# A change to a kernel

A Trainium2 kernel in Tile for eight cores. Each change is traced through the code before it is run; then its result is given, and at the end why.

## The inputs

From the reference program:

~~~python
D_MODEL = 1024
BATCH = 1
SEQ = 256
DEPTH = 2
GRID_W = 64
CTX_LEN = 256
N_MIXERS = 3
N_MOD = 6
EPS = 1e-6
S5_GROUP = 16
S5_GROUPS = D_MODEL // S5_GROUP
S5_STATE = 64
N_DIRS = 2
DT_MIN = 1e-3
DT_MAX = 1e-1
POOL_WINDOWS = (2, 4, 8, 16)
POOL_GROUPS = len(POOL_WINDOWS)
POOL_WIDTH = D_MODEL // POOL_GROUPS
FNET_GROUPS = 4
FNET_WIDTH = D_MODEL // FNET_GROUPS
D_FF = 2816
N_EXPERTS = 8
TOP_K = 2
D_FF_EXPERT = 3584
N_S5_LAYERS = (DEPTH - 1) // N_MIXERS + 1
N_POOL_LAYERS = (DEPTH - 2) // N_MIXERS + 1
N_FNET_LAYERS = (DEPTH - 3) // N_MIXERS + 1
N_DENSE_LAYERS = (DEPTH + 1) // 2
N_MOE_LAYERS = DEPTH // 2
kernel_name = "hybrid_s5_pool_fourier_moe_dit"
~~~

The reference program's inputs, by name, type and shape, before any split over the cores:

~~~text
x: bfloat16 [1, 256, 1024]
c: bfloat16 [1, 1024]
ctx: bfloat16 [1, 256, 1024]
c_ctx: bfloat16 [1024]
ada_w: bfloat16 [2, 1024, 6144]
ada_b: bfloat16 [2, 6144]
norm_mix: bfloat16 [2, 1024]
norm_ffn: bfloat16 [2, 1024]
norm_final: bfloat16 [1024]
s5_lambda_re: bfloat16 [1, 2, 64, 64]
s5_lambda_im: bfloat16 [1, 2, 64, 64]
s5_log_step: bfloat16 [1, 2, 64]
s5_b_re: bfloat16 [1, 2, 64, 64, 16]
s5_b_im: bfloat16 [1, 2, 64, 64, 16]
s5_c_re: bfloat16 [1, 2, 64, 16, 64]
s5_c_im: bfloat16 [1, 2, 64, 16, 64]
s5_d: bfloat16 [1, 1024]
s5_glu_w: bfloat16 [1, 1024, 1024]
s5_glu_b: bfloat16 [1, 1024]
pool_w: bfloat16 [1, 4, 256, 256]
pool_b: bfloat16 [1, 1024]
pool_scale: bfloat16 [1, 1024]
fnet_w: bfloat16 [0, 1024, 1024]
fnet_b: bfloat16 [0, 1024]
ffn_w_gate: bfloat16 [1, 1024, 2816]
ffn_w_up: bfloat16 [1, 1024, 2816]
ffn_w_down: bfloat16 [1, 2816, 1024]
moe_router: bfloat16 [1, 1024, 8]
moe_w_gate: bfloat16 [1, 8, 1024, 3584]
moe_w_up: bfloat16 [1, 8, 1024, 3584]
moe_w_down: bfloat16 [1, 8, 3584, 1024]
~~~

## The kernel

This version passes the check below. Parts that the changes do not touch are left out, as marked.

~~~python
import contextlib
import numpy as np
import ml_dtypes
import concourse.bass as bass
from concourse import mybir
DBG = None
BF = mybir.dt.bfloat16
F32 = mybir.dt.float32
ALU = mybir.AluOpType
ACTF = mybir.ActivationFunctionType
S3 = ("core_a", "core_b", "hbm")
EPS = 1e-6
def input_shard_spec():
    g = (None, None, S3)
    return {
        "s5_lambda_re": g + (None,),
        "s5_lambda_im": g + (None,),
        "s5_log_step": g,
        "s5_b_re": g + (None, None),
        "s5_b_im": g + (None, None),
        "s5_c_re": g + (None, None),
        "s5_c_im": g + (None, None),
        "s5_d": (None, S3),
        "s5_glu_w": (None, None, S3),
        "s5_glu_b": (None, S3),
        "ffn_w_gate": (None, None, S3),
        "ffn_w_up": (None, None, S3),
        "ffn_w_down": (None, S3, None),
        "moe_w_gate": (None, S3, None, None),
        "moe_w_up": (None, S3, None, None),
        "moe_w_down": (None, S3, None, None),
    }
def _consts():
    kk = np.tile(np.concatenate([7.0 - np.arange(8), [1.0, 8.0, 0.5], 8.0 * np.arange(64)]), (128, 1))
    kk[64:, 0:8] = np.arange(8)
    f32 = np.ascontiguousarray(kk.astype(np.float32))
    iota = np.tile(np.arange(256), (128, 1))
    ident = np.eye(128)
    sel = np.zeros((128, 2, 64))
    for blk in range(2):
        for c in range(32):
            for sh in range(2):
                sel[blk * 64 + c * 2 + sh, sh, blk * 32 + c] = 1
    pools = []
    for win in (2, 4, 8, 16):
        m = np.zeros((64, 64))
        for t in range(64):
            lo, hi = max(t - win // 2, 0), min(t + win // 2, 64)
            m[t, lo:hi] = 1.0 / (hi - lo)
            m[t, t] -= 1.0
        b = np.zeros((128, 128))
        b[:64, :64] = m.T
        b[64:, 64:] = m.T
        pools.append(b)
    tri = np.triu(np.ones((128, 128)), 1)
    ones = np.ones((128, 128))
    raw = np.zeros((128, 152), dtype=ml_dtypes.bfloat16)
    raw[:, 0:150] = f32.view(ml_dtypes.bfloat16)
    bf = np.concatenate([ident, sel.reshape(128, 128)] + pools + [tri, ones, iota], axis=1).astype(ml_dtypes.bfloat16)
    bf = np.concatenate([raw, bf], axis=1)
    shift = np.zeros((128, 480))
    for k in range(128):
        shift[k, k + 112] = 1
        shift[k, 352 + 112 + k % 16] = 1
    return np.ascontiguousarray(bf), shift.astype(ml_dtypes.bfloat16)
def kernel(tc, ins, outs):
    nc = tc.nc
    V, A, PL, T, SP = nc.vector, nc.scalar, nc.gpsimd, nc.tensor, nc.sync
    out = outs[0]
    dep = mybir.DependencyInfo(mybir.DependencyClass.Sync, mybir.DependencyReason.DATA)
    def after(i, m):
        tc.add_manual_dep(i.ins, m.ins.name, dep, reason="pace")
        return i
    def dump(name, ap):
        if DBG is None:
            return
        t = nc.dram_tensor("dbg_" + name, list(ap.shape), ap.dtype, kind="Internal")
        DBG[name] = "dbg_" + name
        SP.dma_start(out=t[:] if len(ap.shape) == 1 else t[:], in_=ap)
    pid_sp = SP.partition_id()
    pid_v = V.partition_id()
    pid_p = PL.partition_id()
    cb_np, cs_np = _consts()
    cb_d = nc.inline_tensor(cb_np, name="cst_bf16")
    m4_d = nc.inline_tensor(np.ascontiguousarray(np.tile(np.eye(32), (4, 4)).astype(np.float32)), name="cst_m4")
# ... lines 86 to 93 left out
    ):
        def psa(shape=(128, 512), dt=F32):
            return PSA.tile(list(shape), dt, name="pa", tag="pa")
        def psb(shape=(128, 1024), dt=F32):
            return PSB.tile(list(shape), dt, name="pb", tag="pb")
        cur = {"A": 57344, "B": 114688, "G": 43008, "W": 28672}
        def ralloc(reg, shape, dt, name):
            n = int(np.prod(shape[1:])) * (4 if dt == F32 else 2)
            t = R.tile(list(shape), dt, name=name, tag=name, offset=cur[reg])
            cur[reg] += (n + 31) // 32 * 32
            lim = {"A": 114688, "B": 172032, "G": 57344, "W": 43008}[reg]
            assert cur[reg] <= lim, (name, cur[reg])
            return t
        def ct(shape, dt, name, off):
            return C.tile(list(shape), dt, name=name, tag=name, offset=off)
        def pt(shape, dt, name):
            return P.tile(list(shape), dt, name=name, tag=name)
        RB0 = RBP.tile([128, 2048], BF, name="RB0")
        RB1 = RBP.tile([128, 2048], BF, name="RB1")
        adag = RBP.tile([128, 8, 18], F32, name="adag")
# ... lines 114 to 116 left out
        iota = cb[:, 1024:1280]
        ident = cb[:, 0:128]
        sel = cb[:, 128:256].rearrange("p (s c) -> p s c", s=2)
        poolm = cb[:, 256:768].rearrange("p (w c) -> p w c", w=4)
        tri = cb[:, 768:896]
        ones = cb[:, 896:1024]
        es = contextlib.ExitStack()
        cc = es.enter_context(tc.collective(replica_groups=[list(range(8))], shared_outs=[RB0[:], RB1[:], adag[:]], sems=11))
        def ag(dst, src, i, pat, rearr=False):
            kw = {"rearrange": pat} if rearr else {"repeat": pat}
            inc = cc.remote_dma_broadcast_einops(dst, src, remote_sem=cc.sems[i], **kw)
            return cc.wait_inc(cc.sems[i], inc, acquire=[dst])
        ccol = pt([128, 2, 8], BF, "ccol")
        lam = ralloc("G", [8, 2, 128], BF, "lam")
# ... lines 131 to 141 left out
        SP.dma_start(out=lst[:], in_=ins["s5_log_step"][0].rearrange("d g -> g d"))
        SP.dma_start(out=lam[:, 0, :].rearrange("g (d p) -> g d p", d=2), in_=ins["s5_lambda_re"][0].rearrange("d g p -> g d p"))
        SP.dma_start(out=lam[:, 1, :].rearrange("g (d p) -> g d p", d=2), in_=ins["s5_lambda_im"][0].rearrange("d g p -> g d p"))
        A.dma_start(out=cball[:, 0:280], in_=cb_d[:, 0:280])
        A.activation(dum2[:], mhalf[:], ACTF.Exp)
        SP.dma_start(out=ccol[:, 0, :], in_=ins["c_ctx"][:].rearrange("(p k) -> p k", k=8))
        SP.dma_start(out=ccol[:, 1, :], in_=ins["c"][0].rearrange("(p k) -> p k", k=8))
        X = ralloc("B", [128, 4, 1024], BF, "X")
# ... lines 150 to 152 left out
        SP.dma_start(out=X[64:128], in_=ins["x"][0].rearrange("(p s) n -> p s n", s=4))
# ... lines 154 to 156 left out
        awv = [ins["ada_w"][l].rearrange("(p k) n -> p k n", k=8) for l in range(2)]
        SP.dma_start(out=wm[:, :, 0, :], in_=awv[0][:, :, bass.ds(pid_sp * 128, 128)])
        rowt = pt([1, 3, 128], BF, "rowt")
        SP.dma_start(out=rowt[:, 0, :], in_=ins["ada_b"][0:1, bass.ds(pid_sp * 128, 128)])
        SP.dma_start(out=rowt[:, 1, :], in_=ins["ada_b"][0:1, bass.ds(pid_sp * 128 + 1024, 128)])
        SP.dma_start(out=rowt[:, 2, :], in_=ins["norm_mix"][0:1, bass.ds(pid_sp * 128, 128)])
        SP.dma_start(out=wm[:, :, 1, :], in_=awv[0][:, :, bass.ds(pid_sp * 128 + 1024, 128)])
        SP.dma_start(out=cb[:, 128:1024], in_=cb_d[:, 280:1176])
        csh = ralloc("B", [128, 480], BF, "csh")
        SP.dma_start(out=dcolb[:], in_=ins["s5_d"][0].rearrange("(p o) -> p o", o=1))
        AN = (4, 5)
# ... lines 168 to 170 left out
        def lawb(l, h):
            SP.dma_start(out=awb[l][:, 4 * h : 4 * h + 4], in_=awv[l][:, 4 * h : 4 * h + 4, bass.ds(pid_sp * (128 * AN[l]) + (6144 - 1024 * AN[l]), 128 * AN[l])])
        def lvb(l):
            SP.dma_start(out=vr[41 + 4 * l : 45 + 5 * l], in_=ins["ada_b"][l, bass.ds(pid_sp * (128 * AN[l]) + (6144 - 1024 * AN[l]), 128 * AN[l])].rearrange("(t p) -> t p", p=128))
        lawb(0, 0)
        lvb(0)
        lvb(1)
        SP.dma_start(out=vr[0:8], in_=ins["norm_mix"][1].rearrange("(k p) -> k p", p=128))
        lawb(0, 1)
        SP.dma_start(out=vr[8:24], in_=ins["norm_ffn"][:].rearrange("l (k p) -> (l k) p", p=128))
        SP.dma_start(out=vr[24:32], in_=ins["pool_b"][0].rearrange("(k p) -> k p", p=128))
        SP.dma_start(out=vr[32:40], in_=ins["pool_scale"][0].rearrange("(k p) -> k p", p=128))
        SP.dma_start(out=vr[40:41], in_=ins["s5_glu_b"][:])
        lawb(1, 0)
        lawb(1, 1)
        gluw = ct([128, 8, 128], BF, "gluw", 5632)
        SP.dma_start(out=gluw[:], in_=ins["s5_glu_w"][0].rearrange("(k p) n -> p k n", p=128))
        wfg = ralloc("B", [128, 8, 352], BF, "wfg")
        wfu = ralloc("B", [128, 8, 352], BF, "wfu")
        wfd = ralloc("B", [128, 3, 1024], BF, "wfd")
        SP.dma_start(out=wfg[:], in_=ins["ffn_w_gate"][0].rearrange("(k p) n -> p k n", p=128))
        SP.dma_start(out=wfu[:], in_=ins["ffn_w_up"][0].rearrange("(k p) n -> p k n", p=128))
        poolw = pt([128, 8, 256], BF, "poolw")
        SP.dma_start(out=wfd[:, 0:2], in_=ins["ffn_w_down"][0, 0:256].rearrange("(k p) n -> p k n", p=128))
        SP.dma_start(out=wfd[0:96, 2], in_=ins["ffn_w_down"][0, 256:352])
        r9f = pt([128, 8, 8], BF, "r9f")
        gsrc = ins["moe_w_gate"][0, 0].rearrange("(k p) n -> p k n", p=128)
        usrc = ins["moe_w_up"][0, 0].rearrange("(k p) n -> p k n", p=128)
        dsrc = ins["moe_w_down"][0, 0].rearrange("(f p) n -> p f n", p=128)
        wg, wu, wd = [None] * 4, [None] * 4, [None] * 4
        def load_gu(i, up, qs, m=None):
            wl, src, base, nm = (wu, usrc, 57344, "wu%d") if up else (wg, gsrc, 0, "wg%d")
            if wl[i] is None:
                wl[i] = R.tile([128, 8, 896], BF, name=nm % i, tag=nm % i, offset=base + 14336 * i)
            t = wl[i]
            for a_, b_ in qs:
                d_ = SP.dma_start(out=t[:, a_:b_], in_=src[:, a_:b_, 896 * i : 896 * i + 896])
                if m is not None:
                    after(d_, m)
        FULL = ((0, 4), (4, 8))
        def load_d(p):
            t = R.tile([128, 28, 256], BF, name="wd%d" % p, tag="wd%d" % p, offset=114688 + 14336 * p)
            for a_, b_ in ((0, 14), (14, 28)) if p < 3 else ((0, 14), (14, 21), (21, 28)):
                SP.dma_start(out=t[:, a_:b_], in_=dsrc[:, a_:b_, 256 * p : 256 * p + 256])
            wd[p] = t
        def rsq(dst, src, n, shape, E_=PL):
            E_.tensor_scalar(dst, src, 1.0 / n, EPS, ALU.mult, ALU.add)
            PL.tensor_tensor(dst, dst, mhalf[:].to_broadcast(shape), ALU.pow)
        def warm(n, al=psa):
            wt_ = al()
            for _ in range(n):
                T.matmul(wt_[:, 0:512], ident, cb[:, 0:512], start=True, stop=True)
        ms = contextlib.ExitStack()
        ms.enter_context(tc.manual_schedule(engines={mybir.EngineType.PE, mybir.EngineType.Activation, mybir.EngineType.DVE, mybir.EngineType.SP, mybir.EngineType.Pool}))
        zi_ = ralloc("G", [128, 384], BF, "zi_")
        osel = pt([128, 2, 32], BF, "osel")
        PL.memset(zi_[:], 0.0)
        PL.dma_start(out=X[0:64], in_=ins["ctx"][0].rearrange("(p s) n -> p s n", s=4))
        PL.tensor_copy(zi_[:, 128:256], ident)
        PL.tensor_copy(osel[:, 0], zi_[:, bass.ds(pid_p * 32 + 128, 32)])
        PL.tensor_copy(osel[:, 1], zi_[:, bass.ds(pid_p * 32, 32)])
        lstb = ralloc("G", [8, 128], BF, "lstb")
        V.tensor_copy(lstb[:].rearrange("g (d p) -> g d p", d=2), lst[:].unsqueeze(2).to_broadcast([8, 2, 64]))
        pl_ = psa((128, 24), BF)
        for i, s in enumerate((lam[:, 0, :], lam[:, 1, :], lstb[:])):
# ... lines 236 to 241 left out
        def small():
            _n[0] += 1
            return sm[:, _n[0] - 1, :]
        step = small()
        A.activation(step, lt[:, 16:24], ACTF.Exp)
        a_, yb = small(), small()
        V.tensor_tensor(a_, lre, step, ALU.mult)
        V.scalar_tensor_tensor(yb, lim, 1.0 / (2 * np.pi), step, ALU.mult, ALU.mult)
        E = ralloc("G", [128, 8, 10], F32, "E")
        V.tensor_tensor(E[:], a_.unsqueeze(2).to_broadcast([128, 8, 10]), kk[:, 0:10].unsqueeze(1).to_broadcast([128, 8, 10]), ALU.mult)
        A.activation(E[:], E[:], ACTF.Exp)
        th = small()
        A.activation(th, a_, ACTF.Tanh, scale=0.5)
        sct = pt([128, 2, 8], F32, "sct")
        A.activation(sct[:], ccol[:], ACTF.Tanh, scale=0.5)
        MG = 12582912.0
        TPI = 6.283185
# ... lines 259 to 262 left out
        def phase(E_, ph_, pr_, k0, k1):
            n = k1 - k0
            E_.tensor_tensor(ph_[:, 0], yb.unsqueeze(2).to_broadcast([128, 8, n]), kk[:, k0:k1].unsqueeze(1).to_broadcast([128, 8, n]), ALU.mult)
            E_.tensor_scalar(ph_[:, 1], ph_[:, 0], 0.25, None, ALU.add)
            E_.tensor_scalar(pr_[:], ph_[:], MG, -MG, ALU.add, ALU.add)
            E_.tensor_tensor(ph_[:], ph_[:], pr_[:], ALU.subtract)
# ... lines 269 to 271 left out
        with nc.allow_low_precision("sums of at most one nonzero term"):
            V.tensor_reduce(csh[:, 464:480], ident.rearrange("p (a b) -> p b a", b=16), mybir.AxisListType.X, ALU.add)
        sc2 = pt([128, 2, 8], F32, "sc2")
        V.scalar_tensor_tensor(sc2[:], sct[:], 1.0, ccol[:], ALU.add, ALU.mult)
# ... lines 276 to 281 left out
        V.scalar_tensor_tensor(em1, th, 2.0, t0, ALU.mult, ALU.mult)
        nr, t1, t2, t3, t4, l2, kr, ki = [small() for _ in range(8)]
        V.tensor_tensor(l2, lre, lre, ALU.mult)
        V.tensor_tensor(t3, lim, lim, ALU.mult)
# ... lines 286 to 289 left out
        PW = ralloc("G", [128, 2, 8, 9], F32, "PW")
# ... lines 291 to 323 left out
        def bx(t):
            return t.unsqueeze(2).to_broadcast([128, 8, 8, 16])
# ... lines 326 to 375 left out
        CY = ralloc("B", [128, 2, 8, 8, 16], BF, "CY")
# ... lines 377 to 379 left out
        def cy(E_, n1, n2, i):
            E_.tensor_tensor(n1[:], Px[:, 0, :, rev], bx(C1[:, i]), ALU.mult)
            E_.tensor_tensor(n2[:], Px[:, 1, :, rev], bx(C1[:, 1 - i]), ALU.mult)
            E_.tensor_tensor(CY[:, i], n1[:], n2[:], ALU.add if i == 0 else ALU.subtract)
# ... lines 384 to 396 left out
        U = ct([128, 8, 64], BF, "U", 4096)
# ... lines 398 to 405 left out
        def ada_t(pa_, l, t):
            for k in range(8):
                T.matmul(pa_[:, t : t + 1], awb[l][:, k, 128 * t : 128 * t + 128], scb[:, k : k + 1], start=(k == 0), stop=False)
            c_ = 41 + 4 * l + t
            T.matmul(pa_[:, t : t + 1], vr[:], ident[0:50, c_ : c_ + 1], start=False, stop=True)
        def ada_out(pa_, l):
            a_, b_ = (0, 4) if l == 0 else (4, 9)
            i_ = A.activation(adao[:, a_:b_], pa_[:, 0 : b_ - a_], ACTF.Copy)
            ag(adag[:, :, a_:b_], adao[:, a_:b_], 8 * l, "R p f -> S p R f")
            return i_
        K2 = ralloc("W", [128, 2, 128], BF, "K2")
        def k2(d):
            pk = psa((128, 128))
            sl = slice(64 * d, 64 * d + 64)
            for g in range(8):
                o = pk[:, 16 * g : 16 * g + 16]
                T.matmul(o, Bp[sl, 0, g].rearrange("p k h -> p (k h)"), Ct[sl, 0, g], start=(g == 0), stop=False)
                T.matmul(o, Bp[sl, 1, g].rearrange("p k h -> p (k h)"), Ct[sl, 2, g], start=False, stop=(d == 1 and g == 7))
            if d == 0:
                T.matmul(pk[:], csh[:, 352:480], dgd[:], start=False, stop=True)
            return pk
# ... lines 427 to 432 left out
        G = ralloc("A", [128, 2, 8, 64], BF, "G")
        H = [ralloc("W", [128, 8, 32], BF, "H%d" % i) for i in range(2)]
# ... lines 435 to 484 left out
        ada = pt([128, 2, 48], F32, "ada")
        FT = [(0, 128), (128, 128), (256, 96)]
        pYs = [psa((32, 4, 128)) for _ in range(2)]
        pbias = psa((128, 6))
        def bias_mm(i, wt):
            for f, (o, n) in enumerate(FT):
                for k in range(8):
                    T.matmul(pbias[0:n, 3 * i + f : 3 * i + f + 1], wt[:, k, o : o + n], shb[:, 0, k : k + 1], start=(k == 0), stop=(k == 7))
        def pyo(g):
            return pYs[g // 4][:, g % 4, :]
# ... lines 495 to 514 left out
        after(SP.dma_start(out=poolw[:], in_=ins["pool_w"][0].rearrange("g (k p) n -> p (g k) n", p=128)), zi)
        r8 = ralloc("W", [8, 128, 8], BF, "r8")
        after(SP.dma_start(out=r8[:], in_=ins["moe_router"][0].rearrange("(k p) e -> k p e", p=128)), zi)
        after(SP.dma_start(out=cb[:, 1024:1280], in_=cb_d[:, 1176:1432]), zi)
        load_gu(0, False, ((2, 5),), zi)
        wcols = pt([128, 3, 8], F32, "wcols")
# ... lines 521 to 529 left out
        def fold(E_, wt, k):
            if E_ is A:
                A.activation(wt[:, k], wt[:, k], ACTF.Copy, scale=wcols[:, 0, k : k + 1])
            else:
                V.tensor_scalar(wt[:, k], wt[:, k], wcols[:, 0, k : k + 1], None, ALU.mult)
# ... lines 535 to 581 left out
        INV = ct([128, 256], F32, "INV", 14848)
# ... lines 583 to 586 left out
        def gu(f, i, p2):
            o, n = FT[f]
            for k in range(8):
                T.matmul(p2[0:n, i, :], (wfg, wfu)[i][:, k, o : o + n], hall[:, k, :], start=(k == 0), stop=(k == 7))
# ... lines 591 to 593 left out
        for tt in range(2):
# ... lines 595 to 613 left out
        for tt in range(2):
# ... lines 615 to 624 left out
        gus = [C.tile([128, 2, 256], BF, name="gu_%d" % f, tag="gu_%d" % f, offset=(5632, 6656, 18944)[f]) for f in range(3)]
        def e1(f, p_):
            n = FT[f][1]
            V.tensor_tensor(gus[f][0:n], p_[0:n], INV[0:n].unsqueeze(1).to_broadcast([n, 2, 256]), ALU.mult)
            A.activation(gus[f][0:n, 0], gus[f][0:n, 0], ACTF.Silu, bias=bcol[0:n, f : f + 1])
        def e2(f):
            n = FT[f][1]
            V.scalar_tensor_tensor(act[0:n, f], gus[f][0:n, 1], bcol[0:n, 3 + f : 4 + f], gus[f][0:n, 0], ALU.add, ALU.mult)
# ... lines 633 to 643 left out
        def down(m, f):
            o, n = FT[f]
            d_ = pda[m][:] if m < 4 else pdb[m // 2 - 2][:, m % 2, 0:256]
            T.matmul(d_, wfd[0:n, f, m * 128 : m * 128 + 128], act[0:n, f], start=(f == 0), stop=(f == 2))
# ... lines 648 to 675 left out
        def pfold(k):
            g = k // 2
            V.scalar_tensor_tensor(poolw[:, k], poolw[:, k], wcols[:, 1, k : k + 1], pr2[:, 256 * g : 256 * g + 256], ALU.mult, ALU.mult)
# ... lines 679 to 681 left out
        for tt in range(2):
# ... lines 683 to 688 left out
        def pw_t(q):
            pb = psb((128, 8, 128), BF)
            for j in range(8):
                m = 8 * q + j
                g, oc, ic = m // 4, (m // 2) % 2, m % 2
                T.transpose(pb[:, j], poolw[:, 2 * g + ic, 128 * oc : 128 * oc + 128], ident)
            A.activation(pwT[:, 8 * q : 8 * q + 8], pb[:], ACTF.Copy)
        h2o = ct([128, 2, 128], BF, "h2o", 5632)
        h2i = V.tensor_copy(h2o[:], ph2[:])
        h2 = RB1[:].rearrange("p (t c) -> p t c", t=2)
        ag(RB1[:].rearrange("p (t r c) -> p t r c", t=2, r=8), h2o[:], 4, "R p t f -> S p t R f")
        xb = pt([128, 18], F32, "xb")
        jk = ct([128, 2, 128], BF, "jk", 6656)
        for tt in range(2):
            A.activation(jk[:, tt], ph2[:, tt], ACTF.Square, accum_out=xb[:, tt : tt + 1])
        pw_t(0)
        ph2T = psa((128, 256), BF)
        for tt in range(2):
            T.transpose(ph2T[:, 128 * tt : 128 * tt + 128], h2o[:, tt], ident)
        h2T = ct([128, 256], BF, "h2T", 6144)
        V.tensor_copy(h2T[:], ph2T[:])
        plp = psa((128, 16))
        for tt in range(2):
# ... lines 712 to 740 left out
        for tt in range(2):
            for hh in range(2):
                T.matmul(pmx[tt][hh][:], ones, dgp[:, 1, 4 * hh : 4 * hh + 4].rearrange("p k c -> p (k c)"), start=True, stop=False)
        for tt in range(2):
            for hh in range(2):
                T.matmul(pmx[tt][hh][:], ident, h2[:, tt, 512 * hh : 512 * hh + 512], start=False, stop=False)
        ssl = pt([128, 18], F32, "ssl")
        V.tensor_reduce(ssl[:], adag[:].rearrange("p r f -> p f r"), mybir.AxisListType.X, ALU.add)
        iv2 = pt([128, 2], F32, "iv2")
        A.activation(iv2[:], ssl[:, 0:2], ACTF.Sqrt, bias=epsc[:], scale=1.0 / 1024)
        V.reciprocal(iv2[:], iv2[:])
        pmw = ct([128, 2, 4, 128], BF, "pmw", 0)
        for tt in range(2):
            V.tensor_scalar(pmw[:, tt], poolm, iv2[:, tt : tt + 1], None, ALU.mult)
        plt_ = ct([128, 8, 256], BF, "plt", 4096)
        pps = [psb((128, 2, 2, 256)) for _ in range(2)]
        for q in range(4):
            pp = pps[q % 2][:, q // 2]
# ... lines 759 to 761 left out
        for q in range(4):
            pp = pps[q % 2][:, q // 2]
            if q % 2 == 0:
                A.activation(plt_[:, 2 * q : 2 * q + 2], pp, ACTF.Copy)
            else:
                V.tensor_copy(plt_[:, 2 * q : 2 * q + 2], pp)
        pwt = poolw[:, 0:2]
        h3o = poolw[:, 2]
        lgc = pt([128, 2, 8], F32, "lgc")
        h3 = ct([128, 2, 1024], BF, "h3", 15872)
        ss3 = pt([128, 2, 2], F32, "ss3")
        scr3 = ct([128, 1024], BF, "scr3", 0)
        scr5 = ct([128, 1024], BF, "scr5", 2048)
        for tt in range(2):
            for hh in range(2):
                pm_ = pmx[tt][hh]
                for gg in range(2):
# ... lines 779 to 781 left out
                    for kq in range(2):
                        T.matmul(o, plt_[:, 2 * g + kq, 128 * tt : 128 * tt + 128], poolw[:, 2 * g + kq, :], start=False, stop=(gg == 1 and kq == 1))
        px_ = psb((128, 1024))
        prb2 = px_[:, 0:16]
        for v in range(2):
            T.matmul(prb2, ones[0:1, :], rbh[:, v], start=(v == 0), stop=(v == 1))
        rb = pt([128, 16], F32, "rb")
        pl9 = px_[:, 16:32].rearrange("p (t e) -> p t e", t=2)
        for t_ in range(2):
            n = 0
# ... lines 792 to 796 left out
        def sqa(tt, hh):
            cs = (c0, c1)[hh]
            A.activation((scr3, scr5)[tt][:, cs], h3[:, tt, cs], ACTF.Square, accum_out=ss3[:, tt, hh : hh + 1])
        def sqv(tt, hh):
            cs = (c0, c1)[hh]
            V.scalar_tensor_tensor((scr3, scr5)[tt][:, cs], h3[:, tt, cs], 1.0, h3[:, tt, cs], ALU.mult, ALU.mult, accum_out=ss3[:, tt, hh : hh + 1])
        V.tensor_copy(h3[:, 0, c0], pmx[0][0][:])
        A.activation(h3[:, 0, c1], pmx[0][1][:], ACTF.Copy)
        V.tensor_copy(h3[:, 1, c0], pmx[1][0][:])
        sqa(0, 0)
        sqv(0, 1)
        A.activation(h3[:, 1, c1], pmx[1][1][:], ACTF.Copy)
        sqa(1, 0)
        sqv(1, 1)
        pres = px_[:, 512:768]
        for q in range(4):
            for tt in range(2):
                T.matmul(pres[32 * q : 32 * q + 32], osel[:, tt], h3[:, tt, 256 * q : 256 * q + 256], start=(tt == 0), stop=(tt == 1))
        iv3 = pt([128, 2], F32, "iv3")
        V.tensor_tensor(iv3[:], ss3[:, :, 0], ss3[:, :, 1], ALU.add)
        A.activation(iv3[:], iv3[:], ACTF.Sqrt, bias=epsc[:], scale=1.0 / 1024)
        V.tensor_copy(rb[:], prb2)
        V.tensor_tensor(lgc[:], ssl[:, 2:18].rearrange("p (t e) -> p t e", t=2), rb[:, 8:16].unsqueeze(1).to_broadcast([128, 2, 8]), ALU.add)
        V.tensor_tensor(lgc[:], pl9, lgc[:], ALU.add)
        A.activation(h3o[:], pres, ACTF.Copy)
        A.activation(dum2[:], gm0h[:], ACTF.Silu)
        V.reciprocal(iv3[:], iv3[:])
        lg = pt([128, 2, 9], F32, "lg")
        for tt in range(2):
            V.scalar_tensor_tensor(lg[:, tt, 0:8], lgc[:, tt], iv3[:, tt : tt + 1], rb[:, 0:8], ALU.mult, ALU.add)
        mx = pt([128, 2, 8], F32, "mx")
        rt = pt([128, 6, 2], F32, "rt")
        selb = pt([128, 2], BF, "selb")
        for tt in range(2):
            V.max(mx[:, tt], lg[:, tt, 0:8])
        le = lg[:, :, bass.ds(pid_v, 1)].rearrange("p t o -> p (t o)")
        V.tensor_tensor(selb[:], le, mx[:, :, 1], ALU.is_ge)
        V.tensor_tensor(rt[:, 3], selb[:], iv3[:], ALU.mult)
        ppos = px_[:, 32:36]
        pgq = [psb((128, 4, 256))]
        def zfill(n):
            for h in range(n):
                T.matmul(pgq[0][:, 2 * (h % 2) : 2 * (h % 2) + 2].rearrange("p j t -> p (j t)"), zz[:], cb[:, 0:512], start=True, stop=True)
        zfill(3)
        T.matmul(ppos[:, 0:1], tri, selb[:, 0:1], start=True, stop=True)
        T.matmul(ppos[:, 1:2], tri, selb[:, 1:2], start=True, stop=False)
        T.matmul(ppos[:, 1:2], ones, selb[:, 0:1], start=False, stop=True)
        T.matmul(ppos[:, 2:3], ones, selb[:, 0:1], start=True, stop=False)
        T.matmul(ppos[:, 2:3], ones, selb[:, 1:2], start=False, stop=True)
        zfill(4)
        Pi = ct([128, 2, 256], BF, "Pi", 6144)
        Pw = ct([128, 2, 256], BF, "Pw", 18944)
        ni_ = pt([128, 1], mybir.dt.int32, "ni_")
        nf_ = pt([128, 1], F32, "nf_")
        V.tensor_scalar(ni_[:], ppos[:, 2:3], 1.0, None, ALU.max)
        V.tensor_copy(rt[:, 4], ppos[:, 0:2])
        n2_ = pt([128, 1], mybir.dt.int32, "n2_")
        n2f = pt([128, 1], F32, "n2f")
        nw_ = pt([128, 1], mybir.dt.int32, "nw_")
        nwf = pt([128, 1], F32, "nwf")
        for tt in range(2):
            V.tensor_scalar(Pi[:, tt], iota, rt[:, 4, tt : tt + 1], rt[:, 3, tt : tt + 1], ALU.is_equal, ALU.mult)
        nreg = T.value_load(ni_[0:1, 0:1], min_val=1, max_val=256)
        sr1 = T.shape_register(0)
        T.move_shape([sr1], [[(1, nreg)]])
        sr2 = T.shape_register(1)
        sr3 = T.shape_register(2)
        def dmm2(o, l, r_, **kw):
            return T.matmul(o.shape_from_register(sr2), l, r_.shape_from_register(sr2), **kw)
        def dmm(o, l, r_, **kw):
            i_ = T.matmul(o.shape_from_register(sr1), l, r_.shape_from_register(sr1), **kw)
            return i_
        xs = ct([128, 8, 256], BF, "xs", 0)
        pgq.append(psb((128, 4, 256)))
        for c in range(2):
            for j in range(4):
                k = 4 * c + j
                for tt in range(2):
                    (dmm if c == 0 else T.matmul)(pgq[c][:, j], h3[:, tt, 128 * k : 128 * k + 128], Pi[:, tt], start=(tt == 0), stop=(tt == 1))
        for j in range(4):
            V.tensor_scalar(xs[:, j], pgq[0][:, j], wcols[:, 2, j : j + 1], ada[:, 1, 24 + j : 25 + j], ALU.mult, ALU.add)
            k = 4 + j
            A.activation(xs[:, k], pgq[1][:, j], ACTF.Identity, scale=wcols[:, 2, k : k + 1], bias=ada[:, 1, 24 + k : 25 + k])
        V.tensor_copy(nf_[:], ni_[:])
        V.tensor_scalar(n2f[:], nf_[:], 128.5, 255.0, ALU.is_gt, ALU.mult)
        V.tensor_scalar(n2f[:], n2f[:], 1.0, None, ALU.add)
        V.tensor_copy(n2_[:], n2f[:])
        V.tensor_scalar(nwf[:], nf_[:], 64.5, 511.0, ALU.is_lt, ALU.mult)
        V.tensor_scalar(nwf[:], nwf[:], 1.0, None, ALU.add)
        V.tensor_copy(nw_[:], nwf[:])
        V.tensor_tensor(rt[:, 1], mx[:, :, 0], mx[:, :, 1], ALU.add)
        V.scalar_tensor_tensor(rt[:, 1], rt[:, 1], -0.5, le, ALU.mult, ALU.add)
        A.activation(rt[:, 2], rt[:, 1], ACTF.Tanh)
        V.tensor_scalar(rt[:, 2], rt[:, 2], 0.5, 0.5, ALU.mult, ALU.add)
        V.tensor_tensor(rt[:, 2], rt[:, 2], selb[:], ALU.mult)
        for tt in range(2):
            V.tensor_scalar(Pw[:, tt], iota, rt[:, 4, tt : tt + 1], rt[:, 2, tt : tt + 1], ALU.is_equal, ALU.mult)
        for p in range(4):
            load_d(p)
        am = ct([128, 28, 256], BF, "am", 4096)
        pgs = [pmx[a_][b_][:].rearrange("p (j t) -> p j t", j=2) for a_ in range(2) for b_ in range(2)]
        order = [0, 4, 1, 5, 2, 6, 3, 7]
        for ki, k in enumerate(order):
            for b in range(2):
                for h, wl in enumerate((wg, wu)):
                    for j in range(2):
                        f = 2 * b + j
                        dmm(pgs[2 * b + h][:, j], wl[0][:, k, 128 * f : 128 * f + 128], xs[:, k], start=(ki == 0 and j == 0), stop=(ki == 7 and j == 1))
        for b in range(14):
            if b == 2:
                pgt, put = pgq[0][:, 0:2], pgq[0][:, 2:4]
            else:
                pgt, put = pgs[2 * (b % 2)], pgs[2 * (b % 2) + 1]
            if b > 1:
                for pp_, wl in ((pgt, wg), (put, wu)):
                    for j in range(2):
                        f = 2 * b + j
                        for k in range(8):
                            dmm(pp_[:, j], wl[f // 7][:, k, 128 * (f % 7) : 128 * (f % 7) + 128], xs[:, k], start=(k == 0), stop=(k == 7))
            A.activation(am[:, 2 * b : 2 * b + 2], pgt, ACTF.Silu)
            V.tensor_tensor(am[:, 2 * b : 2 * b + 2], am[:, 2 * b : 2 * b + 2], put, ALU.mult)
            if b == 3:
                ppw = psb((128, 2, 256), BF)
                for sl_ in range(2):
                    for tt in range(2):
                        T.transpose(ppw[:, sl_, 128 * tt : 128 * tt + 128], Pw[:, tt, 128 * sl_ : 128 * sl_ + 128], ident)
            if b == 13:
                nreg2 = T.value_load(n2_[0:1, 0:1], min_val=1, max_val=256)
                T.move_shape([sr2], [[(1, nreg2)]])
                nreg3 = T.value_load(nw_[0:1, 0:1], min_val=1, max_val=512)
                T.move_shape([sr3], [[(1, nreg3)]])
                A.activation(dum2[:], ident[:, 0:1], ACTF.Sqrt)
            if b == 3:
                V.tensor_copy(pwt[:], ppw[:])
        nf4 = R.tile([128, 256], BF, name="nf4", tag="nf4", offset=57344)
        for q in range(4):
            SP.dma_start(out=nf4[32 * q : 32 * q + 32], in_=ins["norm_final"][256 * q : 256 * q + 256].partition_broadcast(32))
        m4 = R.tile([128, 128], F32, name="m4", tag="m4", offset=57856)
        SP.dma_start(out=m4[:], in_=m4_d[:])
        mo = R.tile([128, 8, 2, 3, 32], BF, name="mo", tag="mo", offset=0)
        mob = R.tile([128, 8, 2, 32], BF, name="mob", tag="mob", offset=3072)
        yT = R.tile([128, 8, 256], BF, name="yT", tag="yT", offset=4096)
        yb_ = R.tile([128, 8, 2, 128], BF, name="yb", tag="yb", offset=8192)
        def fin_a(m):
            src, sc = pgs[m % 4][:, 0], ada[:, 1, 40 + m : 41 + m]
            if m in (0, 2, 4, 7):
                V.tensor_scalar(yT[:, m], src, sc, None, ALU.mult)
            else:
                A.activation(yT[:, m], src, ACTF.Copy, scale=sc)
            tp = psb((128, 2, 128), BF)
            for sl_ in range(2):
                T.transpose(tp[:, sl_], yT[:, m, 128 * sl_ : 128 * sl_ + 128], ident)
            if m in (0, 2, 4, 6):
                A.activation(yb_[:, m], tp[:], ACTF.Copy)
            else:
                V.tensor_copy(yb_[:, m], tp[:])
        def fin_b(m):
            po = psb((128, 256))
            T.matmul(po[:], yb_[:, m, 0], pwt[:, 0], start=True, stop=False)
            dmm2(po[:], yb_[:, m, 1], pwt[:, 1], start=False, stop=True)
            ov = mo[:, :, m % 2, m // 2, :] if m < 6 else mob[:, :, m % 2, :]
            iv_ = po[:].rearrange("p (s f) -> p s f", s=8)
            if m in (0, 2, 4, 7):
                V.tensor_copy(ov, iv_)
            else:
                A.activation(ov, iv_, ACTF.Copy)
        def pace():
            wt_ = psb()
            T.matmul(wt_[:, 0:512].shape_from_register(sr3), ident, cb[:, 0:512].shape_from_register(sr3), start=True, stop=True)
        def dn(m, f):
            q, j = m // 2, m % 2
            dmm(pgs[m % 4][:, 0], wd[q][:, f, 128 * j : 128 * j + 128], am[:, f], start=(f == 0), stop=(f == 27))
        for m in range(6):
            for f in range(28):
                dn(m, f)
                if m > 0 and f == 15:
                    fin_a(m - 1)
                if m > 0 and f == 27:
                    fin_b(m - 1)
            pace()
        for f in range(14):
            dn(6, f)
        fin_a(5)
        for f in range(14):
            dn(7, f)
# ... lines 982 to 984 left out
        ag(RB0[:, 0:1536].rearrange("p (r f) -> p r f", r=8), mo[:].rearrange("p s h q f -> p s (h q f)"), 5, "R p S f -> S p R f", rearr=True)
        pace()
        for f0 in (14, 21):
            for m in (6, 7):
                for f in range(f0, f0 + 7):
                    dn(m, f)
                if f0 == 21 and m == 7:
                    fin_a(6)
        fin_a(7)
        fin_b(6)
        fin_b(7)
        rb5 = RB0[:, 1536:2048].rearrange("p (r f) -> p r f", r=8)
        inc5 = cc.remote_dma_broadcast_einops(rb5, mob[:].rearrange("p s h f -> p s (h f)"), remote_sem=cc.sems[9], rearrange="R p S f -> S p R f")
        ph4 = psa((128, 256))
        for h in range(2):
# ... lines 1000 to 1009 left out
        scr4 = R.tile([128, 256], BF, name="scr4", tag="scr4", offset=58368)
        h4o = R.tile([128, 256], BF, name="h4o", tag="h4o", offset=58880)
# ... lines 1012 to 1016 left out
        tn = R.tile([128, 256], F32, name="tn", tag="tn", offset=59392)
        V.tensor_tensor(tn[:], ph4[:], nf4[:], ALU.mult)
        A.activation(iv4[:], psf[:], ACTF.Sqrt, bias=epsc[:], scale=1.0 / 1024)
        V.reciprocal(iv4[:], iv4[:])
        V.tensor_scalar(h4o[:], tn[:], iv4[:], None, ALU.mult)
        fins = [RB1[64 * i : 64 * i + 64].rearrange("p (r c) -> p r c", r=8) for i in range(2)]
        inc6 = [cc.remote_dma_broadcast_einops(fins[i], h4o[64 * i : 64 * i + 64], remote_sem=cc.sems[(6, 10)[i]], repeat="R p f -> S p R f") for i in range(2)]
        for i in range(2):
            cc.wait_inc(cc.sems[(6, 10)[i]], inc6[i], acquire=[fins[i]])
            for j in range(2):
                q = 2 * i + j
                (SP if j == 0 else A).dma_start(out=out[0, :, 256 * q : 256 * q + 256].rearrange("(r t) c -> t r c", t=32), in_=fins[i][32 * j : 32 * j + 32])
        ms.close()
        es.close()
~~~

## The check

Each version is built for the chip and then run in the instruction-level simulator with its race detector on. The run must end, and the outputs must be finite and agree with the reference within bounds. A version can fail by a data race, a semaphore race, a deadlock, NaN or inf, wrong values, a read of memory that it has not written, or a refusal by the build. The simulator fills memory that was never written with NaN and refuses most reads of bytes that still belong to an earlier tile. Tile gives a tile its slot at its first write; tiles of one tag take their slots in the order in which the code first writes them, while other ready work may be reordered; a deadlock over slots is found when the kernel is built.

## Change 1, to the kernel above

~~~diff
--- before.py
+++ after.py
@@ -26,9 +26,9 @@
         "ffn_w_gate": (None, None, S3),
         "ffn_w_up": (None, None, S3),
         "ffn_w_down": (None, S3, None),
-        "moe_w_gate": (None, S3, None, None),
-        "moe_w_up": (None, S3, None, None),
-        "moe_w_down": (None, S3, None, None),
+        "moe_w_gate": (None, ("core_a", "core_b"), None, "hbm"),
+        "moe_w_up": (None, ("core_a", "core_b"), None, "hbm"),
+        "moe_w_down": (None, ("core_a", "core_b"), "hbm", None),
     }
 def _consts():
     kk = np.tile(np.concatenate([7.0 - np.arange(8), [1.0, 8.0, 0.5], 8.0 * np.arange(64)]), (128, 1))
@@ -194,9 +194,9 @@
         SP.dma_start(out=wfd[:, 0:2], in_=ins["ffn_w_down"][0, 0:256].rearrange("(k p) n -> p k n", p=128))
         SP.dma_start(out=wfd[0:96, 2], in_=ins["ffn_w_down"][0, 256:352])
         r9f = pt([128, 8, 8], BF, "r9f")
-        gsrc = ins["moe_w_gate"][0, 0].rearrange("(k p) n -> p k n", p=128)
-        usrc = ins["moe_w_up"][0, 0].rearrange("(k p) n -> p k n", p=128)
-        dsrc = ins["moe_w_down"][0, 0].rearrange("(f p) n -> p f n", p=128)
+        gsrc = [ins["moe_w_gate"][0, e].rearrange("(k p) n -> p k n", p=128) for e in range(2)]
+        usrc = [ins["moe_w_up"][0, e].rearrange("(k p) n -> p k n", p=128) for e in range(2)]
+        dsrc = [ins["moe_w_down"][0, e].rearrange("(f p) n -> p f n", p=128) for e in range(2)]
         wg, wu, wd = [None] * 4, [None] * 4, [None] * 4
         def load_gu(i, up, qs, m=None):
             wl, src, base, nm = (wu, usrc, 57344, "wu%d") if up else (wg, gsrc, 0, "wg%d")
@@ -204,14 +204,14 @@
                 wl[i] = R.tile([128, 8, 896], BF, name=nm % i, tag=nm % i, offset=base + 14336 * i)
             t = wl[i]
             for a_, b_ in qs:
-                d_ = SP.dma_start(out=t[:, a_:b_], in_=src[:, a_:b_, 896 * i : 896 * i + 896])
+                d_ = SP.dma_start(out=t[:, a_:b_], in_=src[i // 2][:, a_:b_, 896 * (i % 2) : 896 * (i % 2) + 896])
                 if m is not None:
                     after(d_, m)
         FULL = ((0, 4), (4, 8))
         def load_d(p):
             t = R.tile([128, 28, 256], BF, name="wd%d" % p, tag="wd%d" % p, offset=114688 + 14336 * p)
             for a_, b_ in ((0, 14), (14, 28)) if p < 3 else ((0, 14), (14, 21), (21, 28)):
-                SP.dma_start(out=t[:, a_:b_], in_=dsrc[:, a_:b_, 256 * p : 256 * p + 256])
+                SP.dma_start(out=t[:, a_:b_], in_=dsrc[a_ // 14][:, a_ % 14 : a_ % 14 + b_ - a_, 256 * p : 256 * p + 256])
             wd[p] = t
         def rsq(dst, src, n, shape, E_=PL):
             E_.tensor_scalar(dst, src, 1.0 / n, EPS, ALU.mult, ALU.add)
@@ -765,7 +765,7 @@
                 A.activation(plt_[:, 2 * q : 2 * q + 2], pp, ACTF.Copy)
             else:
                 V.tensor_copy(plt_[:, 2 * q : 2 * q + 2], pp)
-        pwt = poolw[:, 0:2]
+        pwt = poolw[:, 4:8]
         h3o = poolw[:, 2]
         lgc = pt([128, 2, 8], F32, "lgc")
         h3 = ct([128, 2, 1024], BF, "h3", 15872)
@@ -825,72 +825,81 @@
         for tt in range(2):
             V.scalar_tensor_tensor(lg[:, tt, 0:8], lgc[:, tt], iv3[:, tt : tt + 1], rb[:, 0:8], ALU.mult, ALU.add)
         mx = pt([128, 2, 8], F32, "mx")
-        rt = pt([128, 6, 2], F32, "rt")
-        selb = pt([128, 2], BF, "selb")
+        rt = pt([128, 6, 2, 2], F32, "rt")
+        selb = pt([128, 2, 2], BF, "selb")
         for tt in range(2):
             V.max(mx[:, tt], lg[:, tt, 0:8])
-        le = lg[:, :, bass.ds(pid_v, 1)].rearrange("p t o -> p (t o)")
-        V.tensor_tensor(selb[:], le, mx[:, :, 1], ALU.is_ge)
-        V.tensor_tensor(rt[:, 3], selb[:], iv3[:], ALU.mult)
-        ppos = px_[:, 32:36]
+        le = lg[:, :, bass.ds((pid_v // 2) * 2, 2)]
+        V.tensor_tensor(selb[:], le, mx[:, :, 1:2].to_broadcast([128, 2, 2]), ALU.is_ge)
+        V.tensor_tensor(rt[:, 3], selb[:], iv3[:].unsqueeze(2).to_broadcast([128, 2, 2]), ALU.mult)
+        ppos = px_[:, 32:38].rearrange("p (n e) -> p n e", e=2)
         pgq = [psb((128, 4, 256))]
         def zfill(n):
             for h in range(n):
                 T.matmul(pgq[0][:, 2 * (h % 2) : 2 * (h % 2) + 2].rearrange("p j t -> p (j t)"), zz[:], cb[:, 0:512], start=True, stop=True)
         zfill(3)
-        T.matmul(ppos[:, 0:1], tri, selb[:, 0:1], start=True, stop=True)
-        T.matmul(ppos[:, 1:2], tri, selb[:, 1:2], start=True, stop=False)
-        T.matmul(ppos[:, 1:2], ones, selb[:, 0:1], start=False, stop=True)
-        T.matmul(ppos[:, 2:3], ones, selb[:, 0:1], start=True, stop=False)
-        T.matmul(ppos[:, 2:3], ones, selb[:, 1:2], start=False, stop=True)
+        T.matmul(ppos[:, 0], tri, selb[:, 0], start=True, stop=True)
+        T.matmul(ppos[:, 1], tri, selb[:, 1], start=True, stop=False)
+        T.matmul(ppos[:, 1], ones, selb[:, 0], start=False, stop=True)
+        T.matmul(ppos[:, 2], ones, selb[:, 0], start=True, stop=False)
+        T.matmul(ppos[:, 2], ones, selb[:, 1], start=False, stop=True)
         zfill(4)
-        Pi = ct([128, 2, 256], BF, "Pi", 6144)
-        Pw = ct([128, 2, 256], BF, "Pw", 18944)
-        ni_ = pt([128, 1], mybir.dt.int32, "ni_")
-        nf_ = pt([128, 1], F32, "nf_")
-        V.tensor_scalar(ni_[:], ppos[:, 2:3], 1.0, None, ALU.max)
+        Pi = ct([128, 2, 2, 256], BF, "Pi", 6144)
+        Pw = ct([128, 2, 2, 256], BF, "Pw", 17920)
+        ni_ = pt([128, 2], mybir.dt.int32, "ni_")
+        nf_ = pt([128, 2], F32, "nf_")
+        V.tensor_scalar(ni_[:], ppos[:, 2], 1.0, None, ALU.max)
         V.tensor_copy(rt[:, 4], ppos[:, 0:2])
         n2_ = pt([128, 1], mybir.dt.int32, "n2_")
         n2f = pt([128, 1], F32, "n2f")
         nw_ = pt([128, 1], mybir.dt.int32, "nw_")
         nwf = pt([128, 1], F32, "nwf")
-        for tt in range(2):
-            V.tensor_scalar(Pi[:, tt], iota, rt[:, 4, tt : tt + 1], rt[:, 3, tt : tt + 1], ALU.is_equal, ALU.mult)
+        for e in range(2):
+            for tt in range(2):
+                V.tensor_scalar(Pi[:, e, tt], iota, rt[:, 4, tt, e : e + 1], rt[:, 3, tt, e : e + 1], ALU.is_equal, ALU.mult)
         nreg = T.value_load(ni_[0:1, 0:1], min_val=1, max_val=256)
-        sr1 = T.shape_register(0)
-        T.move_shape([sr1], [[(1, nreg)]])
+        sr1 = [T.shape_register(0), T.shape_register(3)]
+        T.move_shape([sr1[0]], [[(1, nreg)]])
         sr2 = T.shape_register(1)
         sr3 = T.shape_register(2)
         def dmm2(o, l, r_, **kw):
             return T.matmul(o.shape_from_register(sr2), l, r_.shape_from_register(sr2), **kw)
-        def dmm(o, l, r_, **kw):
-            i_ = T.matmul(o.shape_from_register(sr1), l, r_.shape_from_register(sr1), **kw)
+        def dmm(e, o, l, r_, **kw):
+            i_ = T.matmul(o.shape_from_register(sr1[e]), l, r_.shape_from_register(sr1[e]), **kw)
             return i_
-        xs = ct([128, 8, 256], BF, "xs", 0)
+        xs = [ct([128, 8, 256], BF, "xs", 0), RB1[:].rearrange("p (k t) -> p k t", k=8)]
         pgq.append(psb((128, 4, 256)))
-        for c in range(2):
+        def gather(e):
+            for c in range(2):
+                for j in range(4):
+                    k = 4 * c + j
+                    for tt in range(2):
+                        l_, r_ = h3[:, tt, 128 * k : 128 * k + 128], Pi[:, e, tt]
+                        if c == 0 or e == 1:
+                            dmm(e, pgq[c][:, j], l_, r_, start=(tt == 0), stop=(tt == 1))
+                        else:
+                            T.matmul(pgq[c][:, j], l_, r_, start=(tt == 0), stop=(tt == 1))
             for j in range(4):
-                k = 4 * c + j
-                for tt in range(2):
-                    (dmm if c == 0 else T.matmul)(pgq[c][:, j], h3[:, tt, 128 * k : 128 * k + 128], Pi[:, tt], start=(tt == 0), stop=(tt == 1))
-        for j in range(4):
-            V.tensor_scalar(xs[:, j], pgq[0][:, j], wcols[:, 2, j : j + 1], ada[:, 1, 24 + j : 25 + j], ALU.mult, ALU.add)
-            k = 4 + j
-            A.activation(xs[:, k], pgq[1][:, j], ACTF.Identity, scale=wcols[:, 2, k : k + 1], bias=ada[:, 1, 24 + k : 25 + k])
+                V.tensor_scalar(xs[e][:, j], pgq[0][:, j], wcols[:, 2, j : j + 1], ada[:, 1, 24 + j : 25 + j], ALU.mult, ALU.add)
+                k = 4 + j
+                A.activation(xs[e][:, k], pgq[1][:, j], ACTF.Identity, scale=wcols[:, 2, k : k + 1], bias=ada[:, 1, 24 + k : 25 + k])
+        gather(0)
+        nregb = T.value_load(ni_[0:1, 1:2], min_val=1, max_val=256)
+        T.move_shape([sr1[1]], [[(1, nregb)]])
         V.tensor_copy(nf_[:], ni_[:])
-        V.tensor_scalar(n2f[:], nf_[:], 128.5, 255.0, ALU.is_gt, ALU.mult)
+        V.tensor_tensor(n2f[:], nf_[:, 0:1], nf_[:, 1:2], ALU.max)
+        V.tensor_scalar(n2f[:], n2f[:], 128.5, 255.0, ALU.is_gt, ALU.mult)
         V.tensor_scalar(n2f[:], n2f[:], 1.0, None, ALU.add)
         V.tensor_copy(n2_[:], n2f[:])
-        V.tensor_scalar(nwf[:], nf_[:], 64.5, 511.0, ALU.is_lt, ALU.mult)
+        V.tensor_tensor(nwf[:], nf_[:, 0:1], nf_[:, 1:2], ALU.add)
+        V.tensor_scalar(nwf[:], nwf[:], 129.5, 511.0, ALU.is_lt, ALU.mult)
         V.tensor_scalar(nwf[:], nwf[:], 1.0, None, ALU.add)
         V.tensor_copy(nw_[:], nwf[:])
-        V.tensor_tensor(rt[:, 1], mx[:, :, 0], mx[:, :, 1], ALU.add)
-        V.scalar_tensor_tensor(rt[:, 1], rt[:, 1], -0.5, le, ALU.mult, ALU.add)
+        V.tensor_tensor(rt[:, 0, 0], mx[:, :, 0], mx[:, :, 1], ALU.add)
+        V.scalar_tensor_tensor(rt[:, 1], rt[:, 0, 0].unsqueeze(2).to_broadcast([128, 2, 2]), -0.5, le, ALU.mult, ALU.add)
         A.activation(rt[:, 2], rt[:, 1], ACTF.Tanh)
         V.tensor_scalar(rt[:, 2], rt[:, 2], 0.5, 0.5, ALU.mult, ALU.add)
         V.tensor_tensor(rt[:, 2], rt[:, 2], selb[:], ALU.mult)
-        for tt in range(2):
-            V.tensor_scalar(Pw[:, tt], iota, rt[:, 4, tt : tt + 1], rt[:, 2, tt : tt + 1], ALU.is_equal, ALU.mult)
         for p in range(4):
             load_d(p)
         am = ct([128, 28, 256], BF, "am", 4096)
@@ -901,32 +910,36 @@
                 for h, wl in enumerate((wg, wu)):
                     for j in range(2):
                         f = 2 * b + j
-                        dmm(pgs[2 * b + h][:, j], wl[0][:, k, 128 * f : 128 * f + 128], xs[:, k], start=(ki == 0 and j == 0), stop=(ki == 7 and j == 1))
+                        dmm(0, pgs[2 * b + h][:, j], wl[0][:, k, 128 * f : 128 * f + 128], xs[0][:, k], start=(ki == 0 and j == 0), stop=(ki == 7 and j == 1))
         for b in range(14):
             if b == 2:
-                pgt, put = pgq[0][:, 0:2], pgq[0][:, 2:4]
-            else:
-                pgt, put = pgs[2 * (b % 2)], pgs[2 * (b % 2) + 1]
+                gather(1)
+            pgt, put = pgs[2 * (b % 2)], pgs[2 * (b % 2) + 1]
             if b > 1:
                 for pp_, wl in ((pgt, wg), (put, wu)):
                     for j in range(2):
                         f = 2 * b + j
                         for k in range(8):
-                            dmm(pp_[:, j], wl[f // 7][:, k, 128 * (f % 7) : 128 * (f % 7) + 128], xs[:, k], start=(k == 0), stop=(k == 7))
+                            dmm(f // 14, pp_[:, j], wl[f // 7][:, k, 128 * (f % 7) : 128 * (f % 7) + 128], xs[f // 14][:, k], start=(k == 0), stop=(k == 7))
             A.activation(am[:, 2 * b : 2 * b + 2], pgt, ACTF.Silu)
             V.tensor_tensor(am[:, 2 * b : 2 * b + 2], am[:, 2 * b : 2 * b + 2], put, ALU.mult)
             if b == 3:
-                ppw = psb((128, 2, 256), BF)
-                for sl_ in range(2):
+                for e in range(2):
                     for tt in range(2):
-                        T.transpose(ppw[:, sl_, 128 * tt : 128 * tt + 128], Pw[:, tt, 128 * sl_ : 128 * sl_ + 128], ident)
+                        V.tensor_scalar(Pw[:, e, tt], iota, rt[:, 4, tt, e : e + 1], rt[:, 2, tt, e : e + 1], ALU.is_equal, ALU.mult)
+            if b == 4:
+                ppw = psb((128, 4, 256), BF)
+                for e in range(2):
+                    for sl_ in range(2):
+                        for tt in range(2):
+                            T.transpose(ppw[:, 2 * e + sl_, 128 * tt : 128 * tt + 128], Pw[:, e, tt, 128 * sl_ : 128 * sl_ + 128], ident)
             if b == 13:
                 nreg2 = T.value_load(n2_[0:1, 0:1], min_val=1, max_val=256)
                 T.move_shape([sr2], [[(1, nreg2)]])
                 nreg3 = T.value_load(nw_[0:1, 0:1], min_val=1, max_val=512)
                 T.move_shape([sr3], [[(1, nreg3)]])
                 A.activation(dum2[:], ident[:, 0:1], ACTF.Sqrt)
-            if b == 3:
+            if b == 4:
                 V.tensor_copy(pwt[:], ppw[:])
         nf4 = R.tile([128, 256], BF, name="nf4", tag="nf4", offset=57344)
         for q in range(4):
@@ -935,25 +948,31 @@
         SP.dma_start(out=m4[:], in_=m4_d[:])
         mo = R.tile([128, 8, 2, 3, 32], BF, name="mo", tag="mo", offset=0)
         mob = R.tile([128, 8, 2, 32], BF, name="mob", tag="mob", offset=3072)
-        yT = R.tile([128, 8, 256], BF, name="yT", tag="yT", offset=4096)
-        yb_ = R.tile([128, 8, 2, 128], BF, name="yb", tag="yb", offset=8192)
-        def fin_a(m):
-            src, sc = pgs[m % 4][:, 0], ada[:, 1, 40 + m : 41 + m]
+        yT = R.tile([128, 8, 2, 256], BF, name="yT", tag="yT", offset=4096)
+        yb_ = R.tile([128, 8, 4, 128], BF, name="yb", tag="yb", offset=14336)
+        def dtile(m, e):
+            if m < 6:
+                return pgs[m % 4][:, e]
+            return pgs[2][:, m - 6] if e == 0 else pgs[(3, 0)[m - 6]][:, 0]
+        def fin_a(m, e0=0, e1=2):
+            src = pgs[m % 4] if m < 6 else dtile(m, e0)
+            d_, sc = (yT[:, m] if m < 6 else yT[:, m, e0]), ada[:, 1, 40 + m : 41 + m]
             if m in (0, 2, 4, 7):
-                V.tensor_scalar(yT[:, m], src, sc, None, ALU.mult)
+                V.tensor_scalar(d_, src, sc, None, ALU.mult)
             else:
-                A.activation(yT[:, m], src, ACTF.Copy, scale=sc)
-            tp = psb((128, 2, 128), BF)
-            for sl_ in range(2):
-                T.transpose(tp[:, sl_], yT[:, m, 128 * sl_ : 128 * sl_ + 128], ident)
+                A.activation(d_, src, ACTF.Copy, scale=sc)
+            tp = psb((128, 2 * (e1 - e0), 128), BF)
+            for e in range(e0, e1):
+                for sl_ in range(2):
+                    T.transpose(tp[:, 2 * (e - e0) + sl_], yT[:, m, e, 128 * sl_ : 128 * sl_ + 128], ident)
             if m in (0, 2, 4, 6):
-                A.activation(yb_[:, m], tp[:], ACTF.Copy)
+                A.activation(yb_[:, m, 2 * e0 : 2 * e1], tp[:], ACTF.Copy)
             else:
-                V.tensor_copy(yb_[:, m], tp[:])
+                V.tensor_copy(yb_[:, m, 2 * e0 : 2 * e1], tp[:])
         def fin_b(m):
             po = psb((128, 256))
-            T.matmul(po[:], yb_[:, m, 0], pwt[:, 0], start=True, stop=False)
-            dmm2(po[:], yb_[:, m, 1], pwt[:, 1], start=False, stop=True)
+            for i in range(4):
+                (dmm2 if i % 2 else T.matmul)(po[:], yb_[:, m, i], pwt[:, i], start=(i == 0), stop=(i == 3))
             ov = mo[:, :, m % 2, m // 2, :] if m < 6 else mob[:, :, m % 2, :]
             iv_ = po[:].rearrange("p (s f) -> p s f", s=8)
             if m in (0, 2, 4, 7):
@@ -965,7 +984,8 @@
             T.matmul(wt_[:, 0:512].shape_from_register(sr3), ident, cb[:, 0:512].shape_from_register(sr3), start=True, stop=True)
         def dn(m, f):
             q, j = m // 2, m % 2
-            dmm(pgs[m % 4][:, 0], wd[q][:, f, 128 * j : 128 * j + 128], am[:, f], start=(f == 0), stop=(f == 27))
+            e = f // 14
+            dmm(e, dtile(m, e), wd[q][:, f, 128 * j : 128 * j + 128], am[:, f], start=(f % 14 == 0), stop=(f % 14 == 13))
         for m in range(6):
             for f in range(28):
                 dn(m, f)
@@ -988,9 +1008,11 @@
             for m in (6, 7):
                 for f in range(f0, f0 + 7):
                     dn(m, f)
+                if f0 == 14:
+                    fin_a(m, 0, 1)
                 if f0 == 21 and m == 7:
-                    fin_a(6)
-        fin_a(7)
+                    fin_a(6, 1, 2)
+        fin_a(7, 1, 2)
         fin_b(6)
         fin_b(7)
         rb5 = RB0[:, 1536:2048].rearrange("p (r f) -> p r f", r=8)
~~~

### Trace

1. Hunks, in the diff's order.
 - Spec: MoE weights split over four core pairs, with the width split by "hbm".
 - Sources: `gsrc`, `usrc` and `dsrc` become lists of two; `load_gu` and `load_d` index them.
 - `pwt` becomes `poolw[:, 4:8]`.
 - Routing: `rt`, `selb`, `le`, `ppos` and `ni_` gain an expert axis.
 - `Pi` doubles at offset 6144; `Pw` doubles and moves from 18944 to 17920; both are in pool C.
 - A second shape register (3); `xs[1]` lies on RB1; `gather(e)`.
 - `gather(1)` moves to `b == 2`, the `Pw` writes to `b == 3`, the transposes to `b == 4`.
 - `yT` and `yb_` double in R; `dtile`, `fin_a`, `fin_b` and `dn` work per expert.
 - The tail calls `fin_a` in halves.

2. Weight slices. A pair holds two experts, and each core holds half the hidden width, 3584/2 = 1792 = 2*896 = 14*128. `load_gu` with i = 0,1 reads expert 0 at columns 0 and 896; i = 2,3 reads expert 1. In `load_d`, (0,14) reads `dsrc[0]` 0:14, (14,21) reads `dsrc[1]` 0:7, and (21,28) reads `dsrc[1]` 7:14. Hidden tile f thus belongs to expert f // 14, as `dmm(f // 14, ...)` uses it. Consistent.

3. Routing shapes. `lg` has 9 columns and `(pid_v // 2) * 2` is at most 6, so the slice ends at 8. `ppos` is `px_[:, 32:38]`, six columns viewed as n=3, e=2; `ppos[:, 1]` closes its group before `ppos[:, 2]` starts. `rt[:, 0, 0]` is [128,2], the shape of the maxima. Each `Pi` scalar is a [128,1] fp32 column. Legal.

4. Pool C byte ranges, per partition:
 - `xs[0]`: 8*256*2 = 4096, so 0..4096.
 - `am`: 28*256*2 = 14336, so 4096..18432.
 - `Pi`: 2*2*256*2 = 2048, so 6144..8192.
 - `h3`: 2*1024*2 = 4096, so 15872..19968.
 - `Pw`: 2048, so 17920..19968. The old one was 18944..19968, above the end of `am`.
 The new `Pw` and `am` share 17920..18432, which is `am[:, 27]` and `Pw[:, 0, 0]`. `am` also covers `Pi` wholly and `h3` from 15872.

5. Does `am` over `Pi` and `h3` stop the machine? `am` is first written at b = 0 by `A.activation(am[:, 2 * b : 2 * b + 2], pgt, ACTF.Silu)`, while `gather(1)` at b = 2 still reads `Pi[:, e, tt]` and `h3`. The slot is free only after those readers. They are PE matmuls into `pgq`, whose earlier readers are the V and A operations of `gather(0)`, placed ahead of the b = 0 activation. PE has the b = 0 and b = 1 matmuls, then `gather(1)`; none reads `am`. So Activation could wait at b = 0 until PE finishes `gather(1)`, and a cycle does not follow from the instruction dependencies here alone. It costs delay, provided allocation is not held to the overall code order.

6. Does `Pw` over `am` close the same way? The first write of `Pw` is at b = 3: `V.tensor_scalar(Pw[:, e, tt], iota, ...)`. By then `am` holds its slot: at b = 0 Activation and V wrote `am[:, 0:2]`, earlier in the code and, under `manual_schedule` with DVE among its engines, earlier on V. `Pw` needs bytes 17920..18432, so its first write must wait until `am` is released, after the last access of `am`.

7. The last accesses of `am` are the reads in `dn`: `dmm(e, dtile(m, e), wd[q][:, f, ...], am[:, f], ...)`, the last at m = 7, f = 27. Before those on PE stand the transposes of `Pw` at b = 4, `T.transpose(ppw[:, 2 * e + sl_, ...], Pw[:, e, tt, ...], ident)`. They need the `Pw` write. On V, behind the blocked `Pw` write, stand `V.tensor_tensor(am[:, 2 * b : 2 * b + 2], ..., put, ALU.mult)` for b = 4..13, which produce what `dn` reads. The Trainium skill also says VectorE is strict FIFO. So the `Pw` write waits for the release of `am`, the release for the `dn` matmuls, and those both for the V multiplies behind the `Pw` write and for transposes that need it.

8. Could reordering open this cycle? `Pw` before `am` would need the `Pw` write ahead of the b = 0 multiplies on V, yet DVE is in the manual set and the code places it after b = 3's multiply. Could the bytes be shared safely since `am[:, 27]` is written only at b = 13, after the transposes? By plain timing they could, but a slot belongs to a tile from its first write; `am` is one tile, not 28. `ct` gives distinct tags and fixed offsets, so no other address exists for `Pw`. The cycle stands.

9. The rest, briefly. `yT` is 8192 bytes, 4096..12288 in R, over `wg0`, last read by f = 6; `yb_` is 14336..22528, over `wg1`, last read by f = 13. Both come after the b loop. `RB1` as `xs[1]` is written after the `h2` reads into `pmx` finish, since `h3` depends on those sums; peers' final broadcasts to RB1 follow this core's `mob` data, which follows the reads. `poolw[:, 4:8]` is overwritten after the pool matmuls.

10. PSUM groups in `dn`: for m < 6, e = 0 (f = 0..13) stops before e = 1 starts in the same bank; a later `first_mm`, by the Trainium skill, clears bits and not data, so the first half survives. For m = 6 and 7, e = 0 uses halves of `pgs[2]` in sequence, while the interleaved e = 1 groups use `pgs[3]` and `pgs[0]`, separate banks. `fin_b` matches `pwt[:, i]` to `yb_[:, m, i]` with i = 2e + sl_. These close.

11. Weighing: arithmetic and shard indexing are coherent. The slot cycle between `Pw` and `am` is unconditional, independent of routing data, and is met when slots are assigned at build. The 512-byte overlap is enough for it. Remaining doubt is whether ownership is per tile or per byte at explicit offsets; the stated first-write slot rule supports per tile. Forecast: a slot deadlock found at build.

Verdict before the run: it deadlocks (chance of passing: 12 in 100).

### Result

The version deadlocked.

~~~text
concourse.bass_interp.DeadlockException: Deadlock detected!
Tile Pw_1260 (needed by I-1511, InstTensorScalarPtr from kernel.py::929) is waiting for a slot of tag 'Pw' (without tag= or offset=, a tile's tag is its name) of pool 'C' (bufs=1); live tiles on the bytes of that tag's free slots: am_1350.
If tiles on the same bytes must be live at the same time, give one of them other bytes, for example with offset= or a larger ring window.
Core 0, ins I-1512, InstTensorScalarPtr from kernel.py::929 deadlocked waiting for instruction I-1511, InstTensorScalarPtr from kernel.py::929 to start in instruction I-1512
Core 0, ins I-1513, InstTensorScalarPtr from kernel.py::929 deadlocked waiting for instruction I-1512, InstTensorScalarPtr from kernel.py::929 to start in instruction I-1513
Core 0, ins I-1548, InstTensorTensor from kernel.py::925 deadlocked waiting for instruction I-1514, InstTensorScalarPtr from kernel.py::929 to start in instruction I-1548
Core 0, ins I-1550, InstMatmult from kernel.py::935 deadlocked waiting for instruction I-1511, InstTensorScalarPtr from kernel.py::929 to complete in instruction I-1550
Core 0, ins I-1551, InstMatmult from kernel.py::935 deadlocked waiting for instruction I-1512, InstTensorScalarPtr from kernel.py::929 to complete in instruction I-1551
Core 0, ins I-1551, InstMatmult from kernel.py::935 deadlocked waiting for instruction I-1550, InstMatmult from kernel.py::935 to start in instruction I-1551
Core 0, ins I-1552, InstMatmult from kernel.py::935 deadlocked waiting for instruction I-1551, InstMatmult from kernel.py::935 to start in instruction I-1552
Core 0, ins I-1552, InstMatmult from kernels/tile_own_042
~~~

## Trying a fix

Steps 6 and 7 found it: Pw_1260's first write, I-1511 at 929, waits for am_1350; line 925's multiply I-1548 and line 935's transposes wait behind it. The message is cut. poolw[:, 4:8], idle until ppw is copied back, can hold Pw.

~~~diff
--- before.py
+++ after.py
@@ -846,5 +846,5 @@
         zfill(4)
         Pi = ct([128, 2, 2, 256], BF, "Pi", 6144)
-        Pw = ct([128, 2, 2, 256], BF, "Pw", 17920)
+        Pw = poolw[:, 4:8].rearrange("p (e t) c -> p e t c", e=2)
         ni_ = pt([128, 2], mybir.dt.int32, "ni_")
         nf_ = pt([128, 2], F32, "nf_")
~~~

Pw becomes 4*256 bf16 elements, 2048 bytes, inside the live tile poolw, so it needs no slot and am can stay live. Pool matmuls read those bytes earlier; the eight transposes read Pw before pwt receives ppw, which Tile orders. h3o at index 2 is untouched. A hidden fault in the second expert's path, RB1 reuse or numerics remains the main risk. Chance of passing: 76 in 100.

The patched version passed the check.

The patched version passed, so the run bears out that taking `Pw` off the bytes of `am` cures the fault for the check; it was not run on a chip. No dependency in the printed code is dropped and no part of the change is given up: `V.tensor_copy(pwt[:], ppw[:])` already had to follow the transposes. The second expert's path, RB1 reuse and the numerics, named as the main risk, passed too.

## Why change 1 failed

The deciding rule comes from the message: a tile's first write waits until every live tile on its bytes is released, and `am` is live as one tile from b = 0. In the kernel before the change, `Pw` lay at 18944, above the end of `am` at 18432, and the code wrote it before `am`. The separate bytes kept these lines out of a cycle. The earlier write alone would not have: had the old `Pw` overlapped `am`, the first write of `am` would have waited for the transposes at b = 3. On PE those stand behind b = 3's matmuls into `pgs[2]` and `pgs[3]`, which wait for b = 1's activation and multiply, and these write `am`.

On a chip. The build stops while the instructions are being ordered, so no program exists and nothing reaches a chip.

The trace in hindsight. The forecast was right. Steps 4, 6 and 7 decided it and hold.

The message settles the doubt in step 11 about ownership: `am` is live as one tile, although `am[:, 27]` is not written until b = 13. It also bears out step 5, since `am` did obtain its slot despite covering `Pi` and part of `h3`; the delay named there was not timed.

Step 8 is right about the cycle but goes too far in "so no other address exists for `Pw`". That holds for the tile as the change placed it. The patched version finds 2048 bytes in `poolw[:, 4:8]`, outside pool C.

The shard, PSUM and RB1 claims of steps 2, 9 and 10 met no objection in the patched version, which keeps those lines. Step 9 does lean on left-out lines: that peers' final broadcasts follow this core's `mob` data depends on how `ph4` is formed, likely in lines 1000 to 1009.

To carry over. When a change grows or moves a tile at a fixed offset, or moves its first write, recompute its byte range against every tile that can be live at that point. If two overlap, check whether any access of the tile written earlier is queued behind the first write of the later one or needs it.
